# TensorE and ScalarE reordering in the head pipeline (value projection, state copy), and filler matmuls around the router

A Trainium2 kernel in raw Bass, reviewed for correctness before it was run.

## The reference

~~~python
import jax, jax.numpy as jnp
from jax import lax
import numpy as np
D_MODEL = 1024
BATCH = 1
SEQ = 256
DEPTH = 1
DEC_BATCH = 1
DEC_SEQ = 64
PAST_LEN = 128
CHUNK = 64
A_HEADS = 8
A_DK = 128
A_DV = 128
D_A = A_HEADS * A_DK
D_B = D_MODEL // 2
CONV_K = 31
N_EXPERTS = 16
N_GROUPS = 4
EXP_PER_GROUP = N_EXPERTS // N_GROUPS
TOP_K = 2
D_FF = D_MODEL
MASK_SCORE = -1.0e4
N_IN = 4 * D_A + 2 * D_B + 2 * D_MODEL
SPLITS = [D_A, 2 * D_A, 3 * D_A, 4 * D_A, 4 * D_A + D_B, 4 * D_A + 2 * D_B,
          4 * D_A + 2 * D_B + D_MODEL]
DN_ALPHA = (2 * DEPTH) ** 0.25
DN_BETA = (8 * DEPTH) ** -0.25
LN_EPS = 1e-5
kernel_name = "hgrn2_conformer_gated_moe_stream_step"
def layer_norm(x, g, b):
    xf = x.astype(jnp.float32)
    mu = jnp.mean(xf, -1, keepdims=True)
    var = jnp.mean(jnp.square(xf - mu), -1, keepdims=True)
    return ((xf - mu) * lax.rsqrt(var + LN_EPS) * g + b).astype(x.dtype)
def rms_norm(x, g):
    xf = x.astype(jnp.float32)
    return xf * lax.rsqrt(jnp.mean(xf * xf, -1, keepdims=True) + LN_EPS) * g
def hgrn_lower_bounds(lb_logits):
    p = jax.nn.softmax(lb_logits.astype(jnp.float32), axis=0)
    return jnp.cumsum(p, axis=0) - p[0]
def gla_block(S, q, k, v, logf):
    L = q.shape[2]
    b = jnp.cumsum(logf, axis=2)
    causal = jnp.tril(jnp.ones((L, L), dtype=jnp.float32))[None, None, :, :, None]
    diff = b[:, :, :, None, :] - b[:, :, None, :, :]
    decay = jnp.exp(jnp.minimum(diff, 0.0)) * causal
    attn = jnp.einsum('bhtd,bhsd,bhtsd->bhts', q, k, decay)
    o = (jnp.einsum('bhts,bhsv->bhtv', attn, v)
         + jnp.einsum('bhtd,bhdv->bhtv', q * jnp.exp(b), S))
    b_last = b[:, :, -1:, :]
    k_dec = k * jnp.exp(b_last - b)
    S_new = (jnp.exp(b_last[:, :, 0, :])[..., None] * S
             + jnp.einsum('bhsd,bhsv->bhdv', k_dec, v))
    return S_new, o
def hgrn_scan(S0, q, k, v, logf):
    B, H, T, _ = q.shape
    n = T // CHUNK
    def to_blocks(a):
        return a.reshape(B, H, n, CHUNK, a.shape[-1]).transpose(2, 0, 1, 3, 4)
    def step(S, blk):
        return gla_block(S, *blk)
    S, o = lax.scan(step, S0, (to_blocks(q), to_blocks(k), to_blocks(v), to_blocks(logf)))
    o = o.transpose(1, 2, 0, 3, 4).reshape(B, H, T, -1)
    return S, o
def token_mixer(h, hg_state, conv_hist, lb, blocked, w_in, hg_norm_g, w_o_a,
                conv_w, conv_b, cn_g, cn_b, w_o_b, w_out):
    B, T, _ = h.shape
    f32 = jnp.float32
    proj = jnp.einsum('btd,dn->btn', h, w_in)
    q, f_pre, i_v, g_o, u_a, u_b, gate_a, gate_b = jnp.split(proj, SPLITS, axis=-1)
    zf = f_pre.astype(f32)
    lb = lb.astype(f32)
    logf = jax.nn.log_sigmoid(zf) + jnp.log1p(lb * jnp.exp(-zf))
    k = (1.0 - lb) * jax.nn.sigmoid(-zf)
    def heads(a):
        return a.astype(f32).reshape(B, T, A_HEADS, -1).transpose(0, 2, 1, 3)
    qh = heads(q) * (A_DK ** -0.5)
    kh, vh, lfh = heads(k), heads(i_v), heads(logf)
    S0 = hg_state.astype(f32)
    if blocked:
        S_new, o = hgrn_scan(S0, qh, kh, vh, lfh)
    else:
        S_new, o = gla_block(S0, qh, kh, vh, lfh)
    o = rms_norm(o, hg_norm_g).transpose(0, 2, 1, 3).reshape(B, T, D_A).astype(h.dtype)
    o = o * jax.nn.silu(g_o)
    y_a = jnp.einsum('btc,cd->btd', o, w_o_a)
    u = u_a * jax.nn.sigmoid(u_b)
    u_full = jnp.concatenate([conv_hist.astype(u.dtype), u], axis=1)
    c = lax.conv_general_dilated(
        u_full, conv_w[:, None, :].astype(u.dtype), window_strides=(1,), padding='VALID',
        dimension_numbers=('NWC', 'WIO', 'NWC'), feature_group_count=D_B) + conv_b
    c = jax.nn.silu(layer_norm(c, cn_g, cn_b))
    y_b = jnp.einsum('btc,cd->btd', c, w_o_b)
    new_conv = u_full[:, -(CONV_K - 1):, :]
    m = jax.nn.sigmoid(gate_a) * y_a + jax.nn.sigmoid(gate_b) * y_b
    out = jnp.einsum('btd,de->bte', m, w_out)
    return out, S_new, new_conv
def moe(h, w_router, router_bias, w_gate, w_up, w_down):
    B, T, _ = h.shape
    f32 = jnp.float32
    logits = jnp.einsum('btd,de->bte', h, w_router).astype(f32)
    scores = jax.nn.softmax(logits, axis=-1)
    sel = scores + router_bias.astype(f32)
    sel_g = sel.reshape(B, T, N_GROUPS, EXP_PER_GROUP)
    group_score = lax.top_k(sel_g, TOP_K)[0].sum(-1)
    g_idx = jnp.argmax(group_score, axis=-1)
    group_mask = jax.nn.one_hot(g_idx, N_GROUPS, dtype=jnp.bool_)[..., None]
    masked = jnp.where(group_mask, sel_g, MASK_SCORE).reshape(B, T, N_EXPERTS)
    _, e_idx = lax.top_k(masked, TOP_K)
    w_sel = jnp.take_along_axis(scores, e_idx, axis=-1)
    w_sel = w_sel / jnp.sum(w_sel, -1, keepdims=True)
    gates = jnp.sum(jax.nn.one_hot(e_idx, N_EXPERTS, dtype=f32) * w_sel[..., None], axis=-2)
    gates = gates.astype(h.dtype)
    y = jnp.zeros_like(h)
    for e in range(N_EXPERTS):
        a = jnp.einsum('btd,df->btf', h, w_gate[e])
        u = jnp.einsum('btd,df->btf', h, w_up[e])
        y = y + gates[..., e:e + 1] * jnp.einsum('btf,fd->btd', jax.nn.silu(a) * u, w_down[e])
    return y
def trunk(x, hg_state, conv_state, blocked, p):
    (ln_in_g, ln_in_b, w_in, lb_logits, hg_norm_g, w_o_a, conv_w, conv_b, cn_g, cn_b,
     w_o_b, w_out, ln1_g, ln1_b, w_router, router_bias, w_gate_e, w_up_e, w_down_e,
     ln2_g, ln2_b) = p
    lbs = hgrn_lower_bounds(lb_logits)
    x = layer_norm(x, ln_in_g, ln_in_b)
    new_hg, new_conv = [], []
    for l in range(DEPTH):
        mix, S_l, c_l = token_mixer(x, hg_state[l], conv_state[l], lbs[l], blocked,
                                    w_in[l], hg_norm_g[l], w_o_a[l], conv_w[l], conv_b[l],
                                    cn_g[l], cn_b[l], w_o_b[l], w_out[l])
        x = layer_norm(DN_ALPHA * x + mix, ln1_g[l], ln1_b[l])
        ff = moe(x, w_router, router_bias, w_gate_e[l], w_up_e[l], w_down_e[l])
        x = layer_norm(DN_ALPHA * x + ff, ln2_g[l], ln2_b[l])
        new_hg.append(S_l.astype(x.dtype))
        new_conv.append(c_l.astype(x.dtype))
    return x, jnp.stack(new_hg), jnp.stack(new_conv)
def setup_inputs(seed: int = 0) -> dict:
    key = jax.random.key(seed)
    ks = jax.random.split(key, 32)
    n = lambda i, s: jax.random.normal(ks[i], s, jnp.float32)
    return {
        "x_prompt": n(0, (BATCH, SEQ, D_MODEL)),
        "x_sample": n(1, (DEC_BATCH, DEC_SEQ, D_MODEL)),
        "state_hgrn": 0.3 * n(2, (DEPTH, DEC_BATCH, A_HEADS, A_DK, A_DV)),
        "state_conv": 0.5 * n(3, (DEPTH, DEC_BATCH, CONV_K - 1, D_B)),
        "ln_in_g": 1.0 + 0.05 * n(4, (D_MODEL,)),
        "ln_in_b": 0.05 * n(5, (D_MODEL,)),
        "w_in": n(6, (DEPTH, D_MODEL, N_IN)) * D_MODEL ** -0.5,
        "lb_logits": 0.5 * n(7, (DEPTH, D_A)),
        "hg_norm_g": 1.0 + 0.05 * n(8, (DEPTH, A_DV)),
        "w_o_a": n(9, (DEPTH, D_A, D_MODEL)) * (D_A ** -0.5 * DN_BETA),
        "conv_w": n(10, (DEPTH, CONV_K, D_B)) * CONV_K ** -0.5,
        "conv_b": 0.02 * n(11, (DEPTH, D_B)),
        "cn_g": 1.0 + 0.05 * n(12, (DEPTH, D_B)),
        "cn_b": 0.05 * n(13, (DEPTH, D_B)),
        "w_o_b": n(14, (DEPTH, D_B, D_MODEL)) * (D_B ** -0.5 * DN_BETA),
        "w_out": n(15, (DEPTH, D_MODEL, D_MODEL)) * (D_MODEL ** -0.5 * DN_BETA),
        "ln1_g": 1.0 + 0.05 * n(16, (DEPTH, D_MODEL)),
        "ln1_b": 0.05 * n(17, (DEPTH, D_MODEL)),
        "w_router": n(18, (D_MODEL, N_EXPERTS)) * D_MODEL ** -0.5,
        "router_bias": 0.01 * n(19, (N_EXPERTS,)),
        "w_gate_e": n(20, (DEPTH, N_EXPERTS, D_MODEL, D_FF)) * D_MODEL ** -0.5,
        "w_up_e": n(21, (DEPTH, N_EXPERTS, D_MODEL, D_FF)) * D_MODEL ** -0.5,
        "w_down_e": n(22, (DEPTH, N_EXPERTS, D_FF, D_MODEL)) * (D_FF ** -0.5 * DN_BETA),
        "ln2_g": 1.0 + 0.05 * n(23, (DEPTH, D_MODEL)),
        "ln2_b": 0.05 * n(24, (DEPTH, D_MODEL)),
    }
def reference(x_prompt, x_sample, state_hgrn, state_conv, ln_in_g, ln_in_b, w_in, lb_logits,
              hg_norm_g, w_o_a, conv_w, conv_b, cn_g, cn_b, w_o_b, w_out, ln1_g, ln1_b,
              w_router, router_bias, w_gate_e, w_up_e, w_down_e, ln2_g, ln2_b):
    p = (ln_in_g, ln_in_b, w_in, lb_logits, hg_norm_g, w_o_a, conv_w, conv_b, cn_g, cn_b,
         w_o_b, w_out, ln1_g, ln1_b, w_router, router_bias, w_gate_e, w_up_e, w_down_e,
         ln2_g, ln2_b)
    bp = x_prompt.shape[0]
    hg0 = jnp.zeros((DEPTH, bp, A_HEADS, A_DK, A_DV), x_prompt.dtype)
    cv0 = jnp.zeros((DEPTH, bp, CONV_K - 1, D_B), x_prompt.dtype)
    y_prompt, hg_prompt, conv_prompt = trunk(x_prompt, hg0, cv0, True, p)
    y_sample, hg_sample, conv_sample = trunk(x_sample, state_hgrn, state_conv, False, p)
    return (y_prompt, y_sample, hg_prompt, conv_prompt, hg_sample, conv_sample)
_drawn_inputs = setup_inputs
def setup_inputs(seed=0):
    import zlib
    import numpy as np
    out = dict(_drawn_inputs(seed))
    spreads = {}
    factors = {'state_hgrn': 6.875, 'hg_norm_g': 4.051, 'conv_b': 4.279, 'cn_g': 4.054, 'cn_b': 3.331}
    for name, (base, spread) in spreads.items():
        noise = np.random.default_rng([zlib.crc32(name.encode()), seed]).standard_normal(out[name].shape)
        drawn = base * np.exp(spread * noise) if base else spread * noise
        out[name] = __import__('jax').numpy.asarray(drawn.astype(out[name].dtype))
    for name, factor in factors.items():
        out[name] = (out[name] * factor).astype(out[name].dtype)
    return out
~~~

## The kernel before

This version passed the check below.

Parts that the change does not touch are left out, as marked.

~~~python
from contextlib import ExitStack
import concourse.bass as bass
from concourse import mybir
F32 = mybir.dt.float32
F32R = mybir.dt.float32r
BF16 = mybir.dt.bfloat16
I32 = mybir.dt.int32
ALU = mybir.AluOpType
ACT = mybir.ActivationFunctionType
AX_X = mybir.AxisListType.X
P = 128
D = 1024
KT = D // P
SEQ, DEC = 256, 64
T = SEQ + DEC
HEADS = 8
DB = 512
CT = DB // P
TAPS = 31
HALO = TAPS - 1
UW = HALO + SEQ + HALO + DEC
CW = UW - HALO
NE = 16
GR = 4
CAP = 64
PAIRS = NE // 2
ROUNDS = T // CAP
RING = 4
SLOTS = 8
PARTS = 12
EPS = 1e-5
ALPHA = 2.0 ** 0.25
QSCALE = float(P) ** -0.5
MASK_SCORE = -1.0e4
TILES = [(0, 128), (128, 128), (256, 64)]
LV = [64, 32, 16, 8, 4, 2, 1]
BLK = 64
LW = 7 * BLK
LEVEL_BANKS = [4, 5, 2]
NG = 12
XO = [0] + [256 + i * T for i in range(6)]
XW = 256 + 6 * T
COFF = {"ident": 0, "reset": 128, "tri": 128 + T, "i64": 256 + T, "i16": 320 + T, "i4": 336 + T}
CWID = 340 + T
# ... lines 45 to 62 left out
LOGIT_BANKS = [6, 7, 4]
U_BANKS = [(0, 1), (2, 3), (5, 7), (1, 3)]
GATE_BANKS = [4, 6, 7, 3]
OA_BANKS = [0, 1, 2, 5]
OB_BANKS = [3, 4, 0, 1]
# ... lines 68 to 81 left out
def build(nc, a, o):
    with ExitStack() as ctx:
        def sb(name, shape, dt=F32):
            return ctx.enter_context(nc.sbuf_tensor(name, shape, dt))
        def sem(name):
            return ctx.enter_context(nc.semaphore(name))
        with ExitStack() as early:
            x_at, w_at = 8 * D, 16 * D
            split_t, split_x, _, split_w = (early.enter_context(nc.sbuf_tensor(name, [P, n], F32R)) for name, n in (
# ... lines 91 to 112 left out
        AR = 11950
        ar = sb("ar", [P, AR])
        ps = ctx.enter_context(nc.psum_tensor("ps", [P, 8, 512], F32))
        def carve(first, *sizes):
# ... lines 117 to 120 left out
            assert at <= AR, at
            return out
        ident = cst[:, 0:P]
        reset = cst[:, COFF["reset"]:COFF["reset"] + T]
        tri = cst[:, COFF["tri"]:COFF["tri"] + P]
# ... lines 126 to 139 left out
        X = [ring[:, 0, b].rearrange("p k n -> p (k n)")[:, 0:XW] for b in range(2)]
# ... lines 141 to 150 left out
        gb1 = gb1f.rearrange("p (g n) -> p g n", g=2)
        x1 = mid[:, 0:3 * D].rearrange("p (t n) -> p t n", t=3)
        g2 = mid[:, 3 * D:4 * D]
        x1T = xT
        b2, yaccf, wrt, rb, L16, S16, Z16, M16, N16, O1, O2, GT16, PS6, G3, G4, rt, cur, cnt, cnti, eXT0, ehs, eh, ehT, eos, ePm, eGm, eGT = carve(
            0, D, 3 * D, KT * NE, NE, *[48] * 8, 72, 24, 24, 144, 18, 20, 4, KT * P, D, D, KT * P, D, 384, 384, 384)
        yacc = yaccf.rearrange("p (t n) -> p t n", t=3)
        eXT = [v.rearrange("p (k n) -> p k n", k=KT) for v in (eXT0, xT[:, :, :].rearrange("p k n -> p (k n)")[:, 0:KT * P])]
        ehT = ehT.rearrange("p (k n) -> p k n", k=KT)
        ePm, eGm, eGT = (v.rearrange("p (t n) -> p t n", t=3) for v in (ePm, eGm, eGT))
# ... lines 161 to 165 left out
        rt = rt.rearrange("p (w t n) -> p w t n", w=3, t=3)
        cur = cur.rearrange("p (w t e) -> p w t e", w=3, t=3)
        flag = cnti[:, 0:1].bitcast(I32)
        const_in, mask_in, rows_in, gb0_in = (sem(n) for n in ("const_in", "mask_in", "rows_in", "gb0_in"))
# ... lines 170 to 181 left out
        st_in = [sem(f"st_in{b}") for b in range(2)]
        names = ("f_done q_done v_done ls_ready w_ready k_ready b_ready dr_ready dl_ready kexp_ready E_ready q_sb ac_ready "
                 "kde_ready xr_ready xk_ready a_done am_ready as_ready qeb_ready kdec_ready kT_done kT_sb s_done sa_sb o_done "
                 "osq_ready rms_done rstd_ready rstd_exp o_out so_ready so_stored hc_dve hp_dve hc_act hp_act hc_pool hp_pool v_sb round")
# ... lines 186 to 204 left out
        def column(tiles, c):
            return tiles[bass.ds(c, 1)].rearrange("o p n -> (o p) n")
        def flat(v):
            return v.rearrange("p k n -> p (k n)")
        su = ring[:, 3].rearrange("p b k n -> p (b k n)").rearrange("p (c s k n) -> p c s k n", c=CT, s=2, k=KT)
        def parts(tensor, first, n):
            v = tensor[:, first:first + n]
            return v.bitcast(F32), v
        rf = ring[:, :, :, :, :].rearrange("p g b k n -> p (g b k n)")
        SLOT, PC = 8 * D, D
# ... lines 215 to 223 left out
        xhk, xhkF, xlk = (v.rearrange("p (k n) -> p k n", k=KT) for v in (xh, xhF, xl))
        sh = slots[:, :, :].rearrange("p b (s k n) -> p b s k n", s=4, k=KT)
        stl = slots[:, :, 0:24 * P].rearrange("p b (k n) -> p b k n", n=P)
        so = ring[:, 2].rearrange("p b k n -> p (b k) n")
# ... lines 228 to 231 left out
        def bcast(v, n):
            return v.rearrange("(o n) -> o n", o=1).to_broadcast([P, n])
        @block.sync
        def _(sp):
# ... lines 236 to 248 left out
            def cols(first, c):
                return column(w_in_c, first // P + c)
            def load_u(c):
                sp.dma_start(flat(su[:, c, 0]), cols(UA0, c)).then_inc(wu_in[c], 16)
                sp.dma_start(flat(su[:, c, 1]), cols(UB0, c)).then_inc(wu_in[c], 16)
            def load_head(i, b):
                c = 2 * i + b
                for s, first in ((0, F0), (1, Q0), (3, V0)):
                    sp.dma_start(flat(sh[:, b, s]), cols(first, c)).then_inc(wh_in[b], 16)
            def load_state(i, b):
                sp.dma_start(hSst[:, b, :], a["state_hgrn"][0, 0, bass.ds(2 * i + b, 1)].rearrange("o p n -> (o p) n")).then_inc(st_in[b], 16)
            def load_pair(b, tiles):
                for s, c in enumerate(tiles):
                    sp.dma_start(flat(stl[:, b, 8 * s:8 * s + 8]), column(w_in_c, c)).then_inc(wg_in[b], 16)
            def load_oa(n):
# ... lines 264 to 273 left out
            with sp.Fori(1, 4) as i:
                for b in range(2):
                    sp.wait_ge(h["v_done"], 2 * i + b - 1)
                    load_head(i, b)
                    sp.wait_ge(h["so_ready"], 2 * i + b - 1)
                    sp.wait_ge(h["o_done"], 2 * i + b - 1)
                    load_state(i, b)
            for b in range(2):
                sp.wait_ge(h["v_done"], 7 + b)
                load_u(2 * b)
                load_u(2 * b + 1)
# ... lines 285 to 345 left out
            sp.wait_ge(h["so_stored"], 256)
            for t, (t0, c) in enumerate(TILES):
                sp.wait_ge(y_ready, t + 1)
                dst = o["y_prompt"][0, t0:t0 + c] if t < 2 else o["y_sample"][0]
                sp.dma_start(dst, yacc[0:c, t, :]).then_inc(y_stored, 16)
            sp.wait_ge(y_stored, 48)
        @block.tensor
        def _(pe):
            def mm(out, lhsT, rhs, start, stop):
                return pe.matmul(out, lhsT, rhs, start=start, stop=stop)
            pe.wait_ge(const_in, 16)
            pe.wait_ge(rows_in, 112)
            pe.wait_ge(setup_done, 1)
            for c in range(CT):
                pe.transpose(ps[:, 7, c * 64:c * 64 + 64], rows_a[0:64, c * P:c * P + P], ident[0:64, 0:64])
            pe.transpose(ps[:, 7, 256:265], hrows_a[0:9, :], ident[0:9, 0:9]).then_inc(rowsT_done, 1)
            def to_features(src, ready, done, copied, banks, first=0, end=3):
                for t in range(first, end):
                    n = TILES[t][1]
                    pe.wait_ge(ready, t + 1)
                    for hf in range(2):
                        bank = banks[2 * t + hf]
                        if bank in banks[:2 * t + hf]:
                            pe.wait_ge(copied, banks.index(bank) + 1)
                        for k in range(4):
                            last = pe.transpose(ps[:, bank, k * P:k * P + n], src[0:n, t, (4 * hf + k) * P:(4 * hf + k + 1) * P], ident[0:n, 0:n])
                        last.then_inc(done, 1)
            to_features(x0, x0_ready, x0T_done, x0T_sb, X0_BANKS)
            def project(bank, hi, lo):
                for k in range(KT):
                    for j, (w, x) in enumerate(((hi, xhk), (lo, xhk), (hi, xlk))):
                        last = mm(ps[:, bank, 0:T], w[:, k * P:k * P + P], x[:, k, :], k == 0 and j == 0, k == KT - 1 and j == 2)
                return last
            pe.wait_ge(x0T_sb, 6)
            pe.wait_ge(xl_ready, 6)
            def cur_f(i, b, first):
                pe.wait_ge(wlo_ready, 2 * (2 * i + b) + 1)
                if not first:
                    pe.wait_ge(h["ls_ready"], 2 * i + b)
                project(0, piece(wh, 0), piece(wl, 0)).then_inc(h["f_done"], 1)
            def cur_q(i, b, first):
                pe.wait_ge(wlo_ready, 2 * (2 * i + b) + 2)
                if not first:
                    pe.wait_ge(h["q_sb"], 2 * i + b)
                project(1, piece(wh, 1), piece(wl, 1)).then_inc(h["q_done"], 1)
            def cur_v(i, b, first):
                pe.wait_ge(wh_in[b], i * 48 + 48)
                if not first:
                    pe.wait_ge(h["v_sb"], 2 * i + b)
                for t, (t0, n) in enumerate(TILES):
                    for k in range(KT):
                        last = mm(ps[0:n, 3, t * P:t * P + P], xT[:, k, t0:t0 + n], sh[:, b, 3, k, :], k == 0, k == KT - 1)
                last.then_inc(h["v_done"], 1)
            def levels(i, b, first):
                n1 = 2 * i + b
                pe.wait_ge(h["xr_ready"], n1 + 1)
                pe.wait_ge(h["xk_ready"], n1 + 1)
                if not first:
                    pe.wait_ge(h["am_ready"], 2 * n1)
                    pe.wait_ge(h["ac_ready"], n1)
                for t, (t0, n) in enumerate(TILES):
                    bank = LEVEL_BANKS[t]
                    for lv in range(1, 8):
                        for m in range(n // BLK):
                            s0 = t0 + BLK * m
                            if lv < 7:
                                lo = ro = X[b][:, XO[lv] + s0:XO[lv] + s0 + BLK]
                            else:
                                lo, ro = hk[:, b, s0:s0 + BLK], hq[:, b, s0:s0 + BLK]
                            last = mm(ps[BLK * m:BLK * m + BLK, bank, (lv - 1) * BLK:lv * BLK], lo, ro, True, True)
                    if t < 2:
                        last = mm(ps[0:BLK, bank, LW:LW + BLK], X[b][:, t0:t0 + BLK], X[b][:, t0 + BLK:t0 + 2 * BLK], True, True)
                    if t:
                        last.then_inc(h["a_done"], 1)
            def prev_kT(i, b, first):
                pe.wait_ge(h["kdec_ready"], 2 * i + b + 1)
                if not first:
                    pe.wait_ge(h["so_ready"], 2 * i + b)
                    pe.wait_ge(h["rstd_ready"], 2 * i + b)
                for t, (t0, n) in enumerate(TILES):
                    last = pe.transpose(ps[0:n, 7, t * P:t * P + P], hkde[:, t0:t0 + n], ident)
                last.then_inc(h["kT_done"], 1)
            def prev_states(i, b):
                n1 = 2 * i + b
                pe.wait_ge(h["kT_sb"], n1 + 1)
                pe.wait_ge(h["v_sb"], n1 + 1)
                for t, (t0, n) in enumerate(TILES):
                    last = mm(ps[:, 7, t * P:t * P + P], hkT[0:n, t, :], hV[0:n, t, :], True, True)
                last.then_inc(h["s_done"], 1)
            def prev_out(i, b, first):
                n1 = 2 * i + b
                if not first:
                    pe.wait_ge(h["o_out"], n1 + 1)
                pe.wait_ge(st_in[b], i * 16 + 16)
                pe.wait_ge(h["qeb_ready"], n1 + 1)
                pe.wait_ge(h["sa_sb"], n1 + 1)
                pe.wait_ge(h["as_ready"], 2 * n1 + 1)
                pe.wait_ge(h["ac_ready"], n1 + 1)
                mm(ps[:, 6, 0:128], hV[:, 0, :], hAS[:, 0, :], True, True)
                mm(ps[:, 6, 128:256], hSA, hqeb[:, 128:256], True, False)
                mm(ps[:, 6, 128:256], hV[:, 1, :], hAS[:, 1, :], False, True)
                mm(ps[:, 6, 256:320], hSst[:, b, :], hqeb[:, 256:320], True, False)
                pe.wait_ge(h["as_ready"], 2 * n1 + 2)
                mm(ps[:, 6, 256:320], hV[0:64, 2, :], hAS[0:64, 2, 0:64], False, True).then_inc(h["o_done"], 1)
            def rms(i, b):
                n1 = 2 * i + b
                pe.wait_ge(h["so_ready"], n1 + 1)
                pe.wait_ge(h["osq_ready"], n1 + 1)
                mm(ps[:, 7, 0:T], ones, hosq, True, True).then_inc(h["rms_done"], 1)
            def head_turn(cur, prev, pprev, first=False, first_prev=False):
                cur_f(*cur, first)
                if pprev:
                    rms(*pprev)
                if prev:
                    levels(*prev, first_prev)
                cur_q(*cur, first)
                if prev:
                    prev_kT(*prev, first_prev)
                cur_v(*cur, first)
                if prev:
                    prev_states(*prev)
                    prev_out(*prev, first_prev)
            head_turn((0, 0), None, None, first=True)
            head_turn((0, 1), (0, 0), None, first_prev=True)
            with pe.Fori(1, 4) as i:
                head_turn((i, 0), (i - 1, 1), (i - 1, 0))
                head_turn((i, 1), (i, 0), (i - 1, 1))
            def conv_value(c):
                pe.wait_ge(ulo_ready, 2 * c + 1)
                project(U_BANKS[c][0], u_hi[c % 2][0][1], u_lo[c % 2][0][1])
            def conv_gate(c):
                pe.wait_ge(ulo_ready, 2 * c + 2)
                project(U_BANKS[c][1], u_hi[c % 2][1][1], u_lo[c % 2][1][1]).then_inc(u_done, 1)
            pe.wait_ge(h["ls_ready"], 8)
            conv_value(0)
            rms(3, 0)
            levels(3, 1, False)
            pe.wait_ge(h["q_sb"], 8)
            conv_gate(0)
            prev_kT(3, 1, False)
            pe.wait_ge(h["am_ready"], 16)
            conv_value(1)
            prev_states(3, 1)
            prev_out(3, 1, False)
            pe.wait_ge(h["v_sb"], 8)
            conv_gate(1)
            pe.wait_ge(h["osq_ready"], 8)
            pe.wait_ge(h["ac_ready"], 8)
            mm(ps[:, 4, 0:T], ones, hosq, True, True).then_inc(h["rms_done"], 1)
            conv_value(2)
            pe.wait_ge(h["so_ready"], 8)
            conv_gate(2)
# ... lines 498 to 515 left out
            def recurrent(n):
# ... lines 517 to 520 left out
                for k in range(KT):
                    last = mm(ps[:, OA_BANKS[n % 4], 0:T], at[:, k, :], oT[:, k, :], k == 0, k == KT - 1)
                last.then_inc(oa_done, 1)
            pe.wait_ge(u_ready, 4)
# ... lines 525 to 529 left out
            for c in range(CT):
                last = mm(ps[:, 6, 0:CW], ones, cT[:, c, :], c == 0, c == CT - 1)
            last.then_inc(cmean_done, 1)
            recurrent(2)
            recurrent(3)
            pe.wait_ge(csq_ready, 1)
            for c in range(CT):
                last = mm(ps[:, 7, 0:CW], ones, csq[:, c, :], c == 0, c == CT - 1)
            last.then_inc(cvar_done, 1)
            for n in range(4, 8):
                recurrent(n)
            pe.wait_ge(crs_ready, 1)
            for s in range(2):
                for c in range(CT):
                    last = pe.transpose(ps[0:HALO, 6 + s, c * P:c * P + P], utail[:, c, s, :], ident)
            last.then_inc(tailT_done, 1)
            pe.wait_ge(cn_ready, 8)
            pe.wait_ge(wb_in, 64)
            for d in range(KT):
                if d == 2 or d == 3:
                    pe.wait_ge(m_ready, d + 3)
                if d >= 4:
                    pe.wait_ge(mb_ready, d - 3)
                for k in range(CT):
                    last = mm(ps[:, OB_BANKS[d % 4], 0:T], sob[k][:, d * P:d * P + P], cn[:, k, :], k == 0, k == CT - 1)
                last.then_inc(yb_done, 1)
            pe.wait_ge(mb_ready, 8)
            pe.wait_ge(m_ready, 8)
            pe.wait_ge(wo_in, 16)
            for t, (t0, n) in enumerate(TILES):
                for k in range(KT):
                    for hf in range(2):
                        last = mm(ps[0:n, 2 * t + hf, :], mT[:, k, t0:t0 + n], so[:, k, hf * 512:hf * 512 + 512], k == 0, k == KT - 1)
                    if k == 0:
                        for kk in range(KT):
                            mm(ps[0:n, 2 * t + kk // 4, (kk % 4) * P:(kk % 4) * P + P], xT[:, kk, t0:t0 + n], alI, False, False)
                last.then_inc(mix_done, 1)
            def logits(t):
                t0, n = TILES[t]
                pe.wait_ge(x1T_sb, 2 * t + 2)
                for k in range(KT):
                    last = mm(ps[0:n, LOGIT_BANKS[t], 0:NE], x1T[:, k, t0:t0 + n], wrt[:, k, :], k == 0, k == KT - 1)
                last.then_inc(logit_done, 1)
            pe.wait_ge(router_in, 32)
            to_features(x1, x1_ready, x1T_done, x1T_sb, X1_BANKS, 0, 2)
            logits(0)
            to_features(x1, x1_ready, x1T_done, x1T_sb, X1_BANKS, 2, 3)
            logits(1)
            logits(2)
            pe.wait_ge(chosen, 1)
            mm(ps[:, 0, 0:3 * NE], tri, rt[:, 1].rearrange("p t n -> p (t n)"), True, False)
            mm(ps[:, 0, NE:3 * NE], ones, rt[:, 1, 0:1, :].to_broadcast([P, 2, NE]), False, False)
            mm(ps[:, 0, 2 * NE:3 * NE], ones, rt[:, 1, 1, :], False, True).then_inc(pos_done, 1)
            for s in range(3):
                last = mm(ps[:, 1, 0:NE], ones, rt[:, 1, s, :], s == 0, s == 2)
            last.then_inc(pos_done, 1)
            def both(bank, lhs, g):
                for kk in range(2):
                    k = 2 * (g % 4) + kk
                    for hf in range(2):
                        for m in range(2):
                            last = mm(ps[64 * m:64 * m + 64, bank + hf, :], lhs[:, k, 64 * m:64 * m + 64], wring[:, g % SLOTS, m, kk, hf * 512:hf * 512 + 512],
                                      k == 0, k == KT - 1)
                return last
            def group(g, i):
                pe.wait_ge(group_in[g % SLOTS], 32 * (2 * PARTS // SLOTS) * i + 32 * (g // SLOTS) + 32)
            def gather(n, b, y_used):
                pe.wait_ge(e["pick_ready"], n + 1)
                if y_used is not None:
                    pe.wait_ge(e["y_added"], y_used)
                for k in range(KT):
                    for t in range(3):
                        last = mm(ps[:, 4 + k // 4, (k % 4) * P:(k % 4) * P + P], x1[:, t, k * P:k * P + P], ePm[:, t, :], t == 0, t == 2)
                last.then_inc(e["eXT_done"], 1)
            def gate(n, i, b):
                pe.wait_ge(e["eXT_a"], n + 1)
                pe.wait_ge(e["eXT_b"], n + 1)
                for g in range(PARTS * b, PARTS * b + 4):
                    group(g, i)
                    both(0, eXT[b], g).then_inc(e["group_used"], 1)
            def up(i, b):
                for g in range(PARTS * b + 4, PARTS * b + 8):
                    group(g, i)
                    both(2, eXT[b], g).then_inc(e["group_used"], 1)
            def hidden_T(n):
                pe.wait_ge(e["eh_ready"], n + 1)
                for k in range(KT):
                    last = pe.transpose(ps[:, k // 4, (k % 4) * P:(k % 4) * P + P], eh[:, k * P:k * P + P], ident)
                last.then_inc(e["ehT_done"], 1)
                pe.wait_ge(e["gpick_ready"], n + 1)
                for t, (_, c) in enumerate(TILES):
                    last = pe.transpose(ps[:, 2, t * P:t * P + c], eGm[0:c, t, :], ident[0:c, 0:c])
                last.then_inc(e["eGT_done"], 1)
            def down(n, i, b):
# ... lines 624 to 628 left out
            def scatter(n):
                pe.wait_ge(e["eos_ready"], n + 1)
                pe.wait_ge(e["eGT_sb"], n + 1)
                for t, (_, c) in enumerate(TILES):
                    for hf in range(2):
                        j = 2 * t + hf
                        if j >= 2:
                            pe.wait_ge(e["y_added"], 6 * n + j - 1)
                        mm(ps[0:c, 4 + j % 2, :], eGT[:, t, 0:c], eos[:, hf * 512:hf * 512 + 512], True, True).then_inc(e["y_done"], 1)
            def sums_back():
                for t, (_, c) in enumerate(TILES):
                    for hf in range(2):
                        last = mm(ps[0:c, 2 * t + hf, :], ident[0:c, 0:c], yacc[0:c, t, hf * 512:hf * 512 + 512], True, False)
                return last
            def last_scatter(n):
                pe.wait_ge(e["eos_ready"], n + 1)
                for t, (_, c) in enumerate(TILES):
                    for hf in range(2):
                        mm(ps[0:c, 2 * t + hf, :], eGT[:, t, 0:c], eos[:, hf * 512:hf * 512 + 512], False, True).then_inc(e["y_done"], 1)
            def expert_pair(i, b, begin=False, end=False):
                n = 2 * i + b
# ... lines 650 to 681 left out
            with pe.If(more != 0):
# ... lines 683 to 687 left out
                pe.wait_ge(e["eos_ready"], PAIRS * ROUNDS)
                for t, (_, c) in enumerate(TILES):
                    for hf in range(2):
                        last = mm(ps[0:c, 2 * t + hf, :], ident[0:c, 0:c], yacc[0:c, t, hf * 512:hf * 512 + 512], True, True)
                last.then_inc(e["y_back"], 1)
        @block.scalar
        def _(act):
# ... lines 695 to 703 left out
            def copy_features(dst, done, copied, banks, high=None):
                for t, (t0, n) in enumerate(TILES):
                    for hf in range(2):
                        act.wait_ge(done, 2 * t + hf + 1)
                        src = ps[:, banks[2 * t + hf], :].rearrange("p (k n) -> p k n", k=4)[:, :, 0:n]
                        if high is not None:
                            signal(act, act.activation(high[:, 4 * hf:4 * hf + 4, t0:t0 + n], src, ACT.Copy), xh_ready, 2 * t + hf + 1)
                        signal(act, act.activation(dst[:, 4 * hf:4 * hf + 4, t0:t0 + n], src, ACT.Copy), copied, 2 * t + hf + 1)
            copy_features(xT, x0T_done, x0T_sb, X0_BANKS, xhk)
            cc = Chain(act, h["hc_act"], 6)
            pc = Chain(act, h["hp_act"], 1)
            def w_high(i, b, q, first=False):
                n = 2 * i + b
                act.wait_ge(wh_in[b], i * 48 + 48)
                if not first:
                    act.wait_ge(h[("f_done", "q_done")[q]], n)
                signal(act, act.activation(piece(wh, q), sh[:, b, q].rearrange("p k n -> p (k n)"), ACT.Copy), whi_ready, 2 * n + q + 1)
            def u_high(c):
                act.wait_ge(wu_in[c], 32)
# ... lines 723 to 764 left out
            def v_copy(i, b, first):
                n = 2 * i + b
                act.wait_ge(h["v_done"], n + 1)
                if not first:
                    act.wait_ge(h["o_done"], n)
# ... lines 770 to 776 left out
            def tile_exp(i, b, first):
# ... lines 778 to 781 left out
                cc(act.activation(heb, hb, ACT.Exp))
                for t, (t0, c) in enumerate(TILES):
                    last = act.activation(hkde[:, t0:t0 + c], hb[:, t0:t0 + c], ACT.Exp, scale=-1.0, bias=hb[:, t0 + c - 1:t0 + c])
                    signal(act, last, h["kde_ready"], 3 * n + t + 1)
            def prev_states(i, b, first):
# ... lines 787 to 793 left out
            def prev_cross(i, b, first):
# ... lines 795 to 798 left out
                signal(act, act.activation(hAS[0:BLK, 0:2, BLK:P], ps[0:BLK, 4:6, LW:LW + BLK], ACT.Copy), h["ac_ready"], n + 1)
            def prev_sa(i, b, first):
                n = 2 * i + b
                act.wait_ge(h["s_done"], n + 1)
# ... lines 803 to 806 left out
            def prev_square(i, b, first):
                n = 2 * i + b
                act.wait_ge(h["o_done"], n + 1)
                if not first:
                    act.wait_ge(h["rms_done"], n)
                signal(act, act.activation(hosq, ps[:, 6, 0:T], ACT.Square), h["osq_ready"], n + 1)
            def store_states(i, b):
                n = 2 * i + b
                act.wait_ge(h["so_ready"], n + 1)
                for s, name in enumerate(("new_hgrn_prompt", "new_hgrn_sample")):
                    act.dma_start(o[name][0, 0, bass.ds(n, 1)].rearrange("o p n -> (o p) n"), hSo[:, s, :]).then_inc(h["so_stored"], 16)
            def pprev_rms(i, b, bank=7):
                n = 2 * i + b
                act.wait_ge(h["rms_done"], n + 1)
                act.wait_ge(h["o_out"], n + 1)
                signal(act, act.activation(hrs, ps[:, bank, 0:T], ACT.Ln, bias=eps1[:, :], scale=1.0 / P), h["rstd_ready"], n + 1)
                signal(act, act.activation(hrs, hrs, ACT.Exp, scale=-0.5), h["rstd_exp"], n + 1)
            def head_turn(cur, nxt, prev, pprev, first=False, first_prev=False):
                forget(*cur, first or first_prev)
                if pprev:
                    pprev_rms(*pprev)
                key_exp(*cur)
                if prev:
                    prev_cross(*prev, first_prev)
                q_copy(*cur, first or first_prev)
                if nxt:
                    w_high(*nxt, 0)
                if prev:
                    prev_states(*prev, first_prev)
                level_exp(*cur)
                tile_exp(*cur, first)
                if nxt:
                    w_high(*nxt, 1)
                else:
                    u_high(0)
                    u_high(1)
                if prev:
                    prev_sa(*prev, first_prev)
                    prev_square(*prev, first_prev)
                    store_states(*prev)
                v_copy(*cur, first)
            head_turn((0, 0), (0, 1), None, None, first=True)
            head_turn((0, 1), (1, 0), (0, 0), None, first_prev=True)
            with act.Fori(1, 3) as i:
                head_turn((i, 0), (i, 1), (i - 1, 1), (i - 1, 0))
                head_turn((i, 1), (i + 1, 0), (i, 0), (i - 1, 1))
            head_turn((3, 0), (3, 1), (2, 1), (2, 0))
            head_turn((3, 1), None, (3, 0), (2, 1))
            pprev_rms(3, 0)
            prev_cross(3, 1, False)
            prev_states(3, 1, False)
            def conv_gate(i, b):
                n = 2 * i + b
                act.wait_ge(u_done, n + 1)
                if i:
                    act.wait_ge(u_ready, b + 1)
                signal(act, act.activation(sgu[:, b, :], ps[:, U_BANKS[n][1], 0:T], ACT.Sigmoid), sgu_ready, n + 1)
            conv_gate(0, 0)
            u_high(2)
            act.preload_act_table_set("natural_log_exp_and_others")
            prev_sa(3, 1, False)
            prev_square(3, 1, False)
            store_states(3, 1)
            pprev_rms(3, 1, bank=4)
            conv_gate(0, 1)
            u_high(3)
            t_high(0, 0, True)
            conv_gate(1, 0)
# ... lines 875 to 913 left out
            for c in range(CT):
                for s, (dst, src) in enumerate(((slice(0, SEQ), slice(0, SEQ)), (slice(SEQ, T), slice(SEQ + HALO, CW)))):
                    signal(act, act.activation(cn[:, c, dst], cT[:, c, src], ACT.Silu, scale=vt[:, c, 32:33], bias=vt[:, c, 33:34]), cn_ready, 2 * c + s + 1)
            act.wait_ge(tailT_done, 1)
# ... lines 918 to 925 left out
            act.wait_ge(x1_ready, 3)
            for t, (_, n) in enumerate(TILES):
                signal(act, act.activation(yacc[0:n, t, :], x1[0:n, t, :], ACT.Copy, scale=ALPHA), yacc_ready, t + 1)
            def gather_copy(n, b):
                act.wait_ge(e["eXT_done"], n + 1)
# ... lines 931 to 971 left out
        def _(pool):
            cc = Chain(pool, h["hc_pool"], 12)
            pc = Chain(pool, h["hp_pool"], 5)
            def key_decay(i, b):
                n = 2 * i + b
                cc.turn(n)
                pool.wait_ge(h["b_ready"], n + 1)
                for lv, hs in enumerate(LV):
                    w = SEQ if lv == 0 else T
                    xv = X[b][:, XO[lv]:XO[lv] + w].rearrange("p (m s) -> p m s", s=2 * hs)[:, :, 0:hs]
# ... lines 982 to 986 left out
            def key_side(i, b):
                n = 2 * i + b
                pool.wait_ge(h["E_ready"], n + 1)
                pool.wait_ge(h["k_ready"], n + 1)
                for lv, hs in enumerate(LV):
                    w = SEQ if lv == 0 else T
                    xv = X[b][:, XO[lv]:XO[lv] + w].rearrange("p (m s) -> p m s", s=2 * hs)[:, :, 0:hs]
# ... lines 994 to 1010 left out
            def last_sums(i, b):
# ... lines 1012 to 1017 left out
                pc.end()
            def head_turn(cur, prev, first_prev=False):
                if prev:
                    level_sums(*prev, first_prev)
                if cur:
                    key_decay(*cur)
                if prev:
                    last_sums(*prev)
                if cur:
                    key_side(*cur)
            head_turn((0, 0), None)
            head_turn((0, 1), (0, 0), True)
# ... lines 1030 to 1034 left out
        def _(dve):
# ... lines 1036 to 1044 left out
            def norm_apply(dst, src, t, n, g, b, rstd, ready, ch):
                ch(dve.scalar_tensor_tensor(dst, src, mv[0:n, t, 0:1], g, ALU.subtract, ALU.mult))
                dve.wait_ge(rstd, t + 1)
                signal(dve, dve.scalar_tensor_tensor(dst, dst, rstd3[0:n, t:t + 1], b, ALU.mult, ALU.add), ready, t + 1)
            for t, (_, n) in enumerate(TILES):
                dve.wait_ge(x_in[t], 16)
                norm_stats([x0[0:n, t, 0:512], x0[0:n, t, 512:1024]], t, n, step)
                ins = dve.bn_aggr(mv[0:n, t, :], stats[0:n, t, :, :].rearrange("p s n -> p (s n)"))
                signal(dve, ins, var0, t + 1)
            dve.wait_ge(gb0_in, 32)
            for t, (_, n) in enumerate(TILES):
                norm_apply(x0[0:n, t, :], x0[0:n, t, :], t, n, gb0[0:n, 0, :], gb0[0:n, 1, :], rstd0, x0_ready, step)
            def x_low(j):
                t0, n = TILES[j // 2]
                hf = j % 2
                dve.wait_ge(x0T_sb, j + 1)
                v = lambda m: m[:, 4 * hf:4 * hf + 4, t0:t0 + n]
                signal(dve, dve.tensor_tensor(v(xlk), v(xT), v(xhkF), ALU.subtract), xl_ready, j + 1)
            def w_low(i, b, q):
                n = 2 * i + b
                dve.wait_ge(whi_ready, 2 * n + q + 1)
                signal(dve, dve.tensor_tensor(piece(wl, q), sh[:, b, q].rearrange("p k n -> p (k n)"), piece(whF, q), ALU.subtract), wlo_ready, 2 * n + q + 1)
            def u_low(c):
                for q in range(2):
# ... lines 1069 to 1099 left out
            def level_decay(i, b):
                n = 2 * i + b
                for lv, hs in enumerate(LV):
                    w = SEQ if lv == 0 else T
                    xv = X[b][:, XO[lv]:XO[lv] + w].rearrange("p (m s) -> p m s", s=2 * hs)
# ... lines 1105 to 1113 left out
            def query_side(i, b):
                n = 2 * i + b
                dve.wait_ge(h["E_ready"], n + 1)
                dve.wait_ge(h["q_sb"], n + 1)
                for lv, hs in enumerate(LV):
                    w = SEQ if lv == 0 else T
                    xv = X[b][:, XO[lv]:XO[lv] + w].rearrange("p (m s) -> p m s", s=2 * hs)[:, :, hs:2 * hs]
# ... lines 1121 to 1157 left out
            def pprev_out(i, b):
                n = 2 * i + b
                dve.wait_ge(h["rstd_exp"], n + 1)
                signal(dve, dve.scalar_tensor_tensor(oT[:, bass.ds(n, 1), :].rearrange("p o n -> p (o n)"), ps[:, 6, 0:T], hv[:, 8:9], hrs, ALU.mult, ALU.mult), h["o_out"], n + 2)
            def head_turn(cur, nxt, prev, pprev, first=False, first_prev=False):
                if prev:
                    level_mask(*prev, first_prev)
# ... lines 1165 to 1347 left out
            step(dve.tensor_copy(rt[:, 0], ps[:, 0, 0:3 * NE].rearrange("p (t n) -> p t n", t=3)))
            def count():
                dve.wait_ge(pos_done, 2)
                step(dve.tensor_reduce(cnt[:, 4:5], ps[:, 1, 0:NE], AX_X, ALU.max))
# ... lines 1352 to 1447 left out
_INS = ["x_prompt", "x_sample", "state_hgrn", "state_conv", "ln_in_g", "ln_in_b", "w_in", "lb_logits", "hg_norm_g", "w_o_a",
        "conv_w", "conv_b", "cn_g", "cn_b", "w_o_b", "w_out", "ln1_g", "ln1_b", "w_router", "router_bias", "w_gate_e",
        "w_up_e", "w_down_e", "ln2_g", "ln2_b"]
_OUTS = [("y_prompt", (1, SEQ, D)), ("y_sample", (1, DEC, D)), ("new_hgrn_prompt", (1, 1, HEADS, P, P)), ("new_conv_prompt", (1, 1, HALO, DB)),
         ("new_hgrn_sample", (1, 1, HEADS, P, P)), ("new_conv_sample", (1, 1, HALO, DB))]
def kernel(**inputs):
# ... lines 1454 to 1466 left out
    for name, v in given.items():
        arrays[f"in_{name}"] = v
        a[name] = nc.dram_tensor(f"in_{name}", v.shape, mybir.dt.from_np(v.dtype), kind="ExternalInput").ap()
    for name, shape in _OUTS:
        o[name] = nc.dram_tensor(f"out_{name}", shape, F32, kind="ExternalOutput").ap()
# ... lines 1472 to 1475 left out
~~~

## The change

The value projection of the current head is split so that its last token tile runs after the previous head's state matmuls. TensorE then has work while ScalarE copies the mid-prompt state, and `prev_sa` moves ahead of `tile_exp` so that copy comes sooner. Around the router, where TensorE would wait on normalisation, copies and expert choice, `keep_busy` issues matmuls with unused results into PSUM bank 5 to keep the array's clock up. No result is meant to change.

~~~diff
--- before.py
+++ after.py
@@ -387,16 +387,21 @@
                 pe.wait_ge(wlo_ready, 2 * (2 * i + b) + 2)
                 if not first:
                     pe.wait_ge(h["q_sb"], 2 * i + b)
                 project(1, piece(wh, 1), piece(wl, 1)).then_inc(h["q_done"], 1)
+            def value_tile(b, t):
+                t0, n = TILES[t]
+                for k in range(KT):
+                    last = mm(ps[0:n, 3, t * P:t * P + P], xT[:, k, t0:t0 + n], sh[:, b, 3, k, :], k == 0, k == KT - 1)
+                return last
             def cur_v(i, b, first):
                 pe.wait_ge(wh_in[b], i * 48 + 48)
                 if not first:
                     pe.wait_ge(h["v_sb"], 2 * i + b)
-                for t, (t0, n) in enumerate(TILES):
-                    for k in range(KT):
-                        last = mm(ps[0:n, 3, t * P:t * P + P], xT[:, k, t0:t0 + n], sh[:, b, 3, k, :], k == 0, k == KT - 1)
-                last.then_inc(h["v_done"], 1)
+                value_tile(b, 0)
+                value_tile(b, 1)
+            def last_v(i, b):
+                value_tile(b, 2).then_inc(h["v_done"], 1)
             def levels(i, b, first):
                 n1 = 2 * i + b
                 pe.wait_ge(h["xr_ready"], n1 + 1)
                 pe.wait_ge(h["xk_ready"], n1 + 1)
@@ -463,8 +468,10 @@
                     prev_kT(*prev, first_prev)
                 cur_v(*cur, first)
                 if prev:
                     prev_states(*prev)
+                last_v(*cur)
+                if prev:
                     prev_out(*prev, first_prev)
             head_turn((0, 0), None, None, first=True)
             head_turn((0, 1), (0, 0), None, first_prev=True)
             with pe.Fori(1, 4) as i:
@@ -563,27 +570,33 @@
                     if k == 0:
                         for kk in range(KT):
                             mm(ps[0:n, 2 * t + kk // 4, (kk % 4) * P:(kk % 4) * P + P], xT[:, kk, t0:t0 + n], alI, False, False)
                 last.then_inc(mix_done, 1)
+            def keep_busy(count):
+                for _ in range(count):
+                    mm(ps[:, 5, :], ident, x1[:, 0, 0:512], True, True)
             def logits(t):
                 t0, n = TILES[t]
                 pe.wait_ge(x1T_sb, 2 * t + 2)
                 for k in range(KT):
                     last = mm(ps[0:n, LOGIT_BANKS[t], 0:NE], x1T[:, k, t0:t0 + n], wrt[:, k, :], k == 0, k == KT - 1)
                 last.then_inc(logit_done, 1)
             pe.wait_ge(router_in, 32)
             to_features(x1, x1_ready, x1T_done, x1T_sb, X1_BANKS, 0, 2)
+            keep_busy(2)
             logits(0)
             to_features(x1, x1_ready, x1T_done, x1T_sb, X1_BANKS, 2, 3)
             logits(1)
             logits(2)
+            keep_busy(8)
             pe.wait_ge(chosen, 1)
             mm(ps[:, 0, 0:3 * NE], tri, rt[:, 1].rearrange("p t n -> p (t n)"), True, False)
             mm(ps[:, 0, NE:3 * NE], ones, rt[:, 1, 0:1, :].to_broadcast([P, 2, NE]), False, False)
             mm(ps[:, 0, 2 * NE:3 * NE], ones, rt[:, 1, 1, :], False, True).then_inc(pos_done, 1)
             for s in range(3):
                 last = mm(ps[:, 1, 0:NE], ones, rt[:, 1, s, :], s == 0, s == 2)
             last.then_inc(pos_done, 1)
+            keep_busy(2)
             def both(bank, lhs, g):
                 for kk in range(2):
                     k = 2 * (g % 4) + kk
                     for hf in range(2):
@@ -833,16 +846,17 @@
                     w_high(*nxt, 0)
                 if prev:
                     prev_states(*prev, first_prev)
                 level_exp(*cur)
+                if prev:
+                    prev_sa(*prev, first_prev)
                 tile_exp(*cur, first)
                 if nxt:
                     w_high(*nxt, 1)
                 else:
                     u_high(0)
                     u_high(1)
                 if prev:
-                    prev_sa(*prev, first_prev)
                     prev_square(*prev, first_prev)
                     store_states(*prev)
                 v_copy(*cur, first)
             head_turn((0, 0), (0, 1), None, None, first=True)
~~~

## The check

The check is the build for the chip, then a run in the instruction-level simulator with its race detector on. The run must end, and the outputs must be finite and agree with the reference within bounds. The ways it can end:

A. it passes
B. a data race: two accesses to the same memory (SBUF, PSUM or DRAM) that nothing orders, a PSUM bank conflict among them
C. a semaphore race: a wait that different increments can meet, or an increment or clear that is not ordered with a wait and can change what the wait sees
D. deadlock or hang: instructions wait on each other for ever, whether the build finds the cycle, the simulator stops, or the run times out
E. NaN or inf turns up in an output or on the way
F. wrong values: finite, but they differ from the reference by more than the check allows
G. a read of memory that was never written or still holds another tile's data, or an access out of bounds
H. the build refuses the kernel: no space, an operand or instruction that the hardware rules do not allow, or a check of the builder such as low-precision accumulation
I. the chip stops the program with an error

## The review, before the run

**Value split, bank 3.** `cur_v` still waits `v_sb >= 2i+b` before its first write. `v_done` rises once per head, now on tile 2, and `v_copy` reads only after it. A reload of `sh[:, b]` waits on `v_done`, so tile 2's weights are covered. `prev_states` reads the previous head's `hV`. Its overwrite in `v_copy` needs the current `v_done` and `o_done >= n`, both of which come later. Safe.

**Deadlock from the later `v_done`.** `prev_states` now runs before the current `v_done` and waits `kT_sb`. ScalarE reaches that copy after `w_high(nxt, 0)`, which needs the load of head n+1. That load needs `v_done >= n`, meaning heads 0 to n-1, which ended in the previous turn. No cycle.

**`prev_sa` before `tile_exp`.** It waits `s_done`. TensorE gets there from `kT_done`, which ScalarE already awaited, plus `kT_sb`, which ScalarE has just signalled, and the previous turn's `v_sb`. Nothing visible on that path needs `tile_exp` of the current head. The old `hSA` was read by the previous `prev_out`, and `prev_square` of the previous turn already waited on that `o_done`. The next bank 7 write, `rms`, still follows `osq_ready`, which comes after `prev_sa`. The hidden lines of `prev_sa` leave a little doubt.

**Filler operands.** `ident` is 128 by 128 and `x1[:, 0, 0:512]` is a full 128-row tile, complete at `x1_ready >= 1`. The output is 512 fp32 columns, one bank. Each matmul has start and stop true and no increment, so no semaphore count moves.

**Filler destination, bank 5.** The three calls differ.

- `keep_busy(8)` follows `logits(2)`, so TensorE has passed `x1_ready >= 3` and `x1T_sb >= 6`. The mixer sums and transposes have been consumed, and the logits sit in banks 6, 7 and 4. Safe.
- The final `keep_busy(2)` follows the position matmuls in banks 0 and 1. The later `gather` into banks 4 and 5 is on the same engine and starts fresh groups. Safe.
- The first `keep_busy(2)` follows `to_features(x1, ..., 0, 2)`, whose strongest wait on VectorE is `x1_ready >= 2`. The mixer output is written to `ps[0:n, 2 * t + hf, :]`, so tile 2 occupies banks 4 and 5, partitions 0 to 63.

The first call deserves the least trust. `norm_apply` takes separate `dst` and `src`. The input norm passes `x0` for both, so the mixer norm very probably passes the PSUM sums as `src` and `x1` as `dst`. Its body reads `src`, waits for rstd, then signals `ready` with t+1. VectorE runs in order, so reaching 2 proves only that tiles 0 and 1 are finished. Tile 2's read of banks 4 and 5 comes after that signal.

TensorE meanwhile passes `x1_ready >= 2`, issues eight transposes and goes straight into `mm(ps[:, 5, :], ident, ...)`. The `x1T_sb` wait in `logits(0)` comes only afterwards. The wait that would cover tile 2, `x1_ready >= 3`, is in the second `to_features`, after the filler.

So a TensorE write over all 128 partitions of bank 5 and a VectorE read of partitions 0 to 63 of that bank have no order between them. VectorE's pass covers 1024 columns, about a microsecond at one element per cycle, which is comparable to the eight transposes. The Trainium skill's PSUM page adds that two engines on one bank and quadrant at once is a collision on silicon. The old code touched banks 4 and 5 only behind `x1_ready >= 3`, as far as the shown code goes.

Two things could save it: the hidden norm code reading tile 2 from an SBUF copy, or a hidden wait inside the first two transposed tiles. Neither is likely. If the overlap also strikes in time, tile 2's values would be corrupt, but the race detector should speak first.

**Numerics.** The filler results are never read, and the reordered work does the same arithmetic.

Chances: A 0.15, B 0.76, C 0.01, D 0.03, E 0.01, F 0.02, G 0.01, H 0.01, I 0.00.

Forecast: B

## The result

The version failed with a data race.

~~~text
PsumBankConflict: PSUM bank conflict (core 0): DVE READ(ps) and the earlier PE WRITE(ps) both use PSUM bank 5, partitions 0-31, and nothing orders them: the earlier instruction is PE instruction #1967 and engine DVE is only synchronized with PE instructions through #1949. Two engines may not access one 2048-byte PSUM bank within the same 32-partition quadrant at the same time, reads included and whether or not their bytes overlap (here partitions 0-127 on PE and 0-63 on DVE): the bank is one single-ported RAM per partition and the hardware does not arbitrate. On trn2 the NEFF runs to completion and NRT reports TRAINIUM_NC_ERROR_TYPE_PSUM_COLLISION (NRT_EXEC_COMPLETED_WITH_ERR, code 1004), a colliding read can return corrupted data and a colliding Activation or DVE write is mostly dropped; measured for every pairing of a PE write, an Activation read or write and a DVE read or write in one block, clean across quadrants and across banks. Order the two with a semaphore wait, or put them on different banks. (neuron-cc's scheduler fences such pairs, in a pass concourse does not run; Tile serializes the accesses to each PSUM bank.)
Prior Instruction I-2128 :  PE Matmult out=[dt.float32@ps_set+2560:[[4096, 128], [1, 512]]] in=[dt.float32@mid_set:[[4472, 128], [1, 512]], dt.float32@cst_set:[[660, 128], [1, 128]]] start_tensor_calc=True stop_tensor_calc=True tile_size=(128, 128) tile_position=(0, 0) 
Current Instruction I-6234 : DVE BNStats wait:S[dve_step]>=42 out=[dt.float32@stats_set+30:[[36, 64], [1, 6]]] in=[dt.float32@ps_set+2560:[[4096, 64], [1, 512]]]  update:S[dve_step]++1
~~~

## The repair

A later version passed the same check. Against the failing version:

~~~diff
--- before.py
+++ after.py
@@ -567,19 +567,19 @@
                 for k in range(KT):
                     for hf in range(2):
                         last = mm(ps[0:n, 2 * t + hf, :], mT[:, k, t0:t0 + n], so[:, k, hf * 512:hf * 512 + 512], k == 0, k == KT - 1)
                     if k == 0:
                         for kk in range(KT):
                             mm(ps[0:n, 2 * t + kk // 4, (kk % 4) * P:(kk % 4) * P + P], xT[:, kk, t0:t0 + n], alI, False, False)
                 last.then_inc(mix_done, 1)
             def keep_busy(count):
                 for _ in range(count):
-                    mm(ps[:, 5, :], ident, x1[:, 0, 0:512], True, True)
+                    mm(ps[:, 2, :], ident, x1[:, 0, 0:512], True, True)
             def logits(t):
                 t0, n = TILES[t]
                 pe.wait_ge(x1T_sb, 2 * t + 2)
                 for k in range(KT):
                     last = mm(ps[0:n, LOGIT_BANKS[t], 0:NE], x1T[:, k, t0:t0 + n], wrt[:, k, :], k == 0, k == KT - 1)
                 last.then_inc(logit_done, 1)
             pe.wait_ge(router_in, 32)
             to_features(x1, x1_ready, x1T_done, x1T_sb, X1_BANKS, 0, 2)
             keep_busy(2)
~~~

## Why

The fault is in the new helper and the place of its first call. `keep_busy` writes `mm(ps[:, 5, :], ident, x1[:, 0, 0:512], True, True)`, which covers all 512 columns of bank 5 on partitions 0-127. The first `keep_busy(2)` stands directly after `to_features(x1, x1_ready, x1T_done, x1T_sb, X1_BANKS, 0, 2)`.

Bank 5 is still in use there. The output projection writes `ps[0:n, 2 * t + hf, :]`, so tile 2 (64 sample rows) has its sums in banks 4 and 5. The message names that data. The read is at `ps_set+2560`, and 2560 / 512 is bank 5, on 64 partitions. The destination is `stats_set+30` with 36 elements per partition. With three tiles of two halves of six values, 30 = 2 * 12 + 6, which is tile 2, second half. The victim is therefore the `BNStats` on the second half of tile 2's sums.

TensorE's strongest wait on the mixer norm at that point is in `to_features`, `pe.wait_ge(ready, t + 1)` with t = 1, so `x1_ready >= 2`. The wait for `x1_ready >= 3` comes with the second `to_features`, after the filler. Had VectorE run this `BNStats` before its second `x1_ready` signal, that wait would have ordered it before the filler. The message says nothing orders the two, so the read comes after that signal.

The other direction is open too. The message says VectorE is synchronized with TensorE only through #1949, and the write is #1967, 18 later. `to_features` over two tiles issues 2 * 2 * 4 = 16 transposes, and two fillers make 18. If waits take no number, #1949 is the last output-projection matmul, the one that raises `mix_done`, and #1967 is the second matmul of the first call. The first, one earlier, is equally unordered.

The tool reports the write as the earlier access. In that order the filler, with its start flag set, has already replaced the sums that tile 2's statistics need. This is more than a shared bank.

The repair changes one line: the filler goes to `ps[:, 2, :]`. Bank 2 held tile 1's first half of the sums. The second `x1_ready` signal says that tile 1 of `x1`, which is computed from those sums, is finished, so its reads of them should lie before it; TensorE has waited for that signal before the first filler. The write is thus ordered after those reads by an existing semaphore, and no wait is added. That is a cure, not a silenced check. The later `up` matmuls into banks 2 and 3 are on the same engine and start fresh groups.

The calls `keep_busy(8)` and the last `keep_busy(2)` come after the `x1_ready >= 3` wait. They were not part of this conflict and moved only because they share the helper. `value_tile`, `last_v` and the earlier `prev_sa` are untouched by the repair and passed with it, so they have nothing to do with the failure.

Left open are the omitted mixer norm lines, including whether `norm_apply` also reads the sums from PSUM, and the contents of `X1_BANKS`. Bank 2 is safe for the first call only if no transpose of the first two tiles still waits there to be copied. The printed lines do not show that, but the passing run supports it.

## On a chip

It can do harm on a chip, depending on timing. The Trainium skill's page "PSUM — Partial Sum Buffer" says that a TensorE write and a VectorE read in one bank and quadrant at once end with status 1004, and the reader mostly gets wrong data. By the code, a filler that lands wholly before the read also replaces tile 2's sums, so the sample rows would be normalised from wrong statistics without any collision being needed.

## The review in hindsight

The review was right. It listed the three filler calls separately and, for the first call and `keep_busy(8)`, named the `x1_ready` count that TensorE had already passed. The deciding step was that the first call follows `to_features(x1, ..., 0, 2)`, "whose strongest wait on VectorE is `x1_ready >= 2`", while `ps[0:n, 2 * t + hf, :]` puts tile 2 in banks 4 and 5.

It had one gap. It looked for the unordered read only in `norm_apply`, supposing that "the mixer norm very probably passes the PSUM sums as `src`". The read reported is the statistics, `BNStats`, which must also read the sums.

The order of the `norm_apply` signals does not settle the statistics. The input norm runs all tiles' statistics before any `norm_apply`. Had the mixer norm done the same, tile 2's statistics would have been safe. The mixer norm is in omitted lines, so its order could not be read there.

## What to carry to other kernels

A matmul whose result nobody reads is still a PSUM write. Choose its bank by asking who last used that bank and which wait already passed by TensorE covers that use.

When a phase runs tile by tile, check every call of a helper against the semaphore count reached at that call: a bank that is free after the third tile may still be live after the second. Count every reader of a sum, the statistics pass as well as the apply pass. A bank whose last reader is already behind a wait can cure the conflict without a new semaphore.
